# A change to a kernel

A Trainium2 kernel in raw Bass. Each change is traced through the code before it is run; then its result is given, and at the end why.

## The inputs

From the reference program:

~~~python
D_MODEL = 1024
BATCH = 1
SEQ = 512
DEPTH = 2
N_MEM = 256
BLOCK_Q = 128
MIX_WIDTH = D_MODEL
MEM_WIDTH = D_MODEL // 4
MAIN_WIDTH = MIX_WIDTH - MEM_WIDTH
MEM_HEADS = 4
MEM_DIM = MEM_WIDTH // MEM_HEADS
MLA_V = 64
MLA_HEADS = MAIN_WIDTH // MLA_V
MLA_NOPE = 64
MLA_ROPE = 32
MLA_QK = MLA_NOPE + MLA_ROPE
Q_LORA = 384
KV_LORA = 256
ROPE_THETA = 10000.0
MAX_POS_OFFSET = 4096
FOX_DIM = 64
FOX_HEADS = MAIN_WIDTH // FOX_DIM
EPS = 1e-6
N_A = (DEPTH + 1) // 2
N_B = DEPTH // 2
A_IN = Q_LORA + KV_LORA + MLA_ROPE + MEM_WIDTH + MIX_WIDTH
B_IN = 3 * MAIN_WIDTH + FOX_HEADS + MEM_WIDTH + MIX_WIDTH
CHUNK = 64
HGRN_BLOCK = 16
SB_BLOCK = 128
N_EVEN = (DEPTH + 1) // 2
N_ODD = DEPTH // 2
A_HEADS = 4
A_DK = 128
A_DV = 128
A_QK = A_HEADS * A_DK
A_V = A_HEADS * A_DV
B_HEADS = 4
B_HD = 128
B_WIDTH = B_HEADS * B_HD
P_EVEN = 2 * A_QK + 2 * A_V + 3 * B_WIDTH
MIX_EVEN = A_V + B_WIDTH
C_HEADS = 8
C_DQK = 64
C_DV = 128
C_QK = C_HEADS * C_DQK
C_V = C_HEADS * C_DV
def setup_inputs(seed=0):
    out = dict(first_inputs(seed))
    for name, value in second_inputs(seed + 1).items():
        if name != "x":
            out[name + "_2"] = value
    return out
def setup_inputs(seed=0):
    import zlib
    import numpy as np
    out = dict(_drawn_inputs(seed))
    spreads = {}
    factors = {'norm_pre': 2.839,
     'norm_post': 4.898,
     'mem_norm': 8.0,
     'q_norm_a': 6.825,
     'kv_norm_a': 4.431,
     'ada_b_2': 2.892,
     'norm_mix_g_2': 8.0,
     'norm_ffn_g_2': 8.0,
     'hgrn_norm_g_2': 8.0,
     'odd_conv_b_2': 64.0,
     'odd_norm_g_2': 64.0,
     'ffn_conv_b_2': 21.402,
     'final_g_2': 8.195,
     'odd_conv_w_2': 5.505}
    for name, (base, spread) in spreads.items():
        noise = np.random.default_rng([zlib.crc32(name.encode()), seed]).standard_normal(out[name].shape)
        drawn = base * np.exp(spread * noise) if base else spread * noise
        out[name] = jnp.asarray(drawn.astype(out[name].dtype))
    for name, factor in factors.items():
        out[name] = (out[name] * factor).astype(out[name].dtype)
    return out
~~~

## The kernel

This version passes the check below. Parts that the changes do not touch are left out, as marked.

~~~python
from contextlib import ExitStack
import numpy as np
import concourse.bass as bass
from concourse import mybir
P = 128
S = 512
NB = S // P
D = 1024
KT = D // P
M = 256
DEPTH = 2
EPS = 1e-6
HEADS = 12
MEM_HEADS = 4
Q_LORA, KV_LORA, ROPE, NOPE = 384, 256, 32, 64
MLA_SCALE = float(NOPE + ROPE) ** -0.5
HD = 64
MAIN = HEADS * HD
FFN = 2816
FT = FFN // P
VF = (MAIN + HEADS) // 2
FFN_PARTS = [(0, 12), (12, 22)]
HG_HEADS = 4
ML_HEADS = 8
GROUP = 32
RING = 3
SPLIT = 2
BY_GROUP = 5
CHUNK = 256
PIECES = 8
OUT_BY_ACT = ((0, 0), (1, 0), (1, 1), (2, 0), (2, 1))
OUT_ORDER = ((0, 0), (1, 0), (0, 1), (1, 1), (2, 0), (3, 0), (2, 1), (3, 1))
ROT = 6
ADA_UNTIL = (18, 24, 36, 48)
ACC = 3
SUMS = 2 * 32
ALU = mybir.AluOpType
ACT = mybir.ActivationFunctionType
AX_X = mybir.AxisListType.X
F32 = mybir.dt.float32
BF16 = mybir.dt.bfloat16
F32R = mybir.dt.float32r
I32 = mybir.dt.int32
U8 = mybir.dt.uint8
WIDE = [S - P * j for j in range(NB)]
OFF = [0, 512, 896, 1152]
PACK = sum(WIDE)
TRI_BANK = [(0, 0), (1, 0), (2, 0), (2, 256)]
VEC_ROWS = {}
for _tile, _names in enumerate([
        [("c_2", 8), ("norm_pre", 16), ("norm_post", 16), ("mem_norm", 8), ("q_norm_a", 3), ("kv_norm_a", 2),
         ("norm_mix_g_2", 16), ("norm_ffn_g_2", 16), ("hgrn_norm_g_2", 4), ("odd_norm_g_2", 8), ("final_g_2", 8),
         ("odd_conv_b_2", 8), ("hgrn_lb_2", 4)],
        [("ada_b_2", 96), ("odd_conv_w_2", 32)],
        [("ffn_conv_b_2", 44), ("ffn_conv_w_2/0", 66)],
        [("ffn_conv_w_2/1", 66)]]):
    _at = 0
    for _n, _k in _names:
        VEC_ROWS[_n] = (_tile, _at, _k)
        _at += _k
VEC_TILES = 4
SHARED = ((), (1, 3, 5))
SPLIT_AT, _at = {}, 0
for _n, _k in [("mem", 8), ("x_a", 8), ("cq", 3), ("ckv", 2), ("y_a", 8), ("x_b", 8), ("y_b", 8), ("x_even", 8),
               ("y_even", 8), ("u_ffn0", 8), ("x_ffn0", 8), ("ffn0/0", 12), ("ffn0/1", 10), ("u_odd", 8), ("x_odd", 8), ("y_odd", 8),
# ... lines 66 to 91 left out
    before = np.where(t <= s, -1e30, 0.0).astype(np.float32)
    return np.concatenate([c, m.reshape(P, -1), before], axis=1)
def weight_plan(a):
    def k8(name, w, lo, hi):
        v = w.rearrange("(t p) n -> p t n", p=P)
        return [(name, v[:, :, c:min(c + CHUNK, hi)], KT, min(CHUNK, hi - c)) for c in range(lo, hi, CHUNK)]
    def halves(name, w, lo, cols):
        v = w.rearrange("(t p) n -> p t n", p=P)
        return [(name, v[:, t:t + KT // 2, lo:lo + cols], KT // 2, cols) for t in (0, KT // 2)]
    plan = []
    ada = [("ada", c[1], KT, CHUNK) for l in range(DEPTH) for c in k8("ada", a["ada_w_2"][l], 0, 6 * D)]
    def add(chunks, behind=()):
        for n, c in enumerate(chunks):
            plan.append(c)
            for _ in range(behind[n] if n < len(behind) else 0):
                plan.append(ada.pop(0))
    for l in range(DEPTH):
        add(k8("mem.v", a["w_mem_kv"][l], M, 2 * M))
    for l in reversed(range(DEPTH)):
        add(k8("mem.k", a["w_mem_kv"][l], 0, M))
    w = a["w_in_a"][0]
    add(k8("in_a.cq", w, 0, 256) + k8("in_a.cq", w, 256, 512) + k8("in_a.kr", w, 512, 672)
        + k8("in_a.qm", w, 672, 928))
    add(k8("in_a.gate", w, 928, 1952))
    q = a["w_q_up_a"][0].rearrange("(t p) (h n) -> p t h n", p=P, n=NOPE + ROPE)
    add([("q_rope", q[:, :, :, NOPE:], 3, HEADS * ROPE), ("q_nope", q[:, :, 0:6, 0:NOPE], 3, 6 * NOPE),
         ("q_nope", q[:, :, 6:HEADS, 0:NOPE], 3, (HEADS - 6) * NOPE)])
    kv = a["w_kv_up_a"][0].rearrange("(t p) (h n) -> p t h n", p=P, n=NOPE + HD)
    add([("kv_up", kv[:, :, :, 0:NOPE], 2, MAIN), ("kv_up", kv[:, :, :, NOPE:NOPE + HD], 2, MAIN)])
    add(k8("out_a", a["w_out"][0], 0, D), (0, 1, 1, 1))
    w = a["w_in_b"][0]
    gates = 2572
# ... lines 124 to 130 stand in the diff
                          ("vb", 3072, ()), ("ga", 1536, (1, 1))):
        add(halves("even." + name, w, lo, 512) if name == "ia" else k8("even." + name, w, lo, lo + 512), behind)
    add(k8("even_out", a["even_w_out_2"][0], 0, D), (0, 1))
    def ffn(l):
        w = a["ffn_w_in_2"][l]
        v = a["ffn_w_out_2"][l].rearrange("(t p) n -> p t n", p=P)
        for lo, hi in FFN_PARTS:
            pairs = zip(k8(f"ffn{l}.a", w, lo * P, hi * P), k8(f"ffn{l}.g", w, FFN + lo * P, FFN + hi * P))
            for n, (x, g) in enumerate(pairs):
                add([x, g], (0, int(lo + n > 0)) if l == 0 else ())
            half = (hi - lo) // 2
            for c in range(0, D, CHUNK):
                add([(f"ffn{l}.out", v[:, t:t + half, c:c + CHUNK], half, CHUNK) for t in (lo, lo + half)],
                    (0, int(l == 0 and (lo == 0 or c < 3 * CHUNK))))
    ffn(0)
# ... lines 146 to 152 stand in the diff
    return plan
BLOCKS = [(0, 1), (2,), (3,)]
EARLY = {13: (0,), 14: (1,), 15: (2,), 16: (3, 4, 5, 6)}
TURNED = 3
TURN = 13 * P
def turned(h):
    return 3 * P if h < HEADS else S
def applied(pair, part):
    if 2 * pair >= HEADS:
        return (part,)
    return ((0,), (1, 2, 3))[part]
def keys(h, i):
    return (i + 1) * P if h < HEADS else M
def column(h, i):
    return keys(h, 0) if i == 1 else 0
def packed(h, i):
    return P * (i * (i + 1) // 2) if h < HEADS else i * M
class Engine:
    def __init__(self, eng):
        self.eng, self.seen = eng, {}
    def wait_ge(self, sem, value):
        if self.seen.get(sem.name, 0) < value:
            self.eng.wait_ge(sem, value)
            self.seen[sem.name] = value
# ... lines 177 to 187 left out
def two_block_kernel(nc, a, out):
# ... lines 189 to 192 left out
    with ExitStack() as ctx:
# ... lines 194 to 256 left out
        v1 = at("v1", 48, NB, MAIN)
# ... lines 258 to 285 left out
        xo = pair("xo", 0, 16, KT, S)
# ... lines 287 to 293 left out
        og = at("og", 85, KT, S)
# ... lines 295 to 357 left out
        first_tiles = {1: [("fa", 0, 0), ("fa", 0, 1)], 2: [("odd.qk", 0), ("odd.qk", 1)], 3: [("fa", 1, 0), ("fa", 1, 1)]}
# ... lines 359 to 374 left out
        def _(eng):
# ... lines 376 to 435 left out
            def ada_sums(lag):
                while counts["sum"] + 2 <= counts["ada"] - lag:
                    j = counts["sum"]
                    pe.wait_ge(ada_done, j + 2)
                    if j:
                        pe.wait_ge(ada_kept, j // 2)
                    for n in range(2):
                        src = acc[:, (j + n) % ACC, :].rearrange("p (h g c) -> p g h c", h=2, g=NB)
                        for g in range(NB):
                            mm = eng.matmul(mod_bank[g * GROUP:(g + 1) * GROUP, SUMS * n:SUMS * (n + 1)], ones[:, 0:GROUP],
                                            src[:, g], start=True, stop=True, skip_group_check=True)
                    mm.then_inc(ada_summed, 2)
                    counts["sum"] += 2
# ... lines 449 to 518 left out
            def project(stage, nchunks, owner, ready, xs, tok=False, lag=None, fill=0, t=0):
                warm(fill)
                for _ in range(nchunks):
                    m, ws = chunk(stage)
                    cols = ws[0].shape[2]
                    if tok:
                        for b in range(NB):
                            tokens((stage, t, b), owner, ws, slice(0, cols), xs, KT, b, ready)
                        t += 1
                    elif cols == CHUNK:
                        wide([(stage, t), (stage, t + 1)], owner, ws, xs, KT, ready)
                        t += 2
                    else:
                        features((stage, t), owner, ws, slice(0, cols), xs, KT, ready)
                    chunk_done(m)
                    if lag is not None:
                        ada_sums(lag)
            def token_group(stage, g, owner, ready, xs, lag, between=None):
                bs = []
                for half in range(2):
# ... lines 539 to 560 left out
                    ada_sums(lag)
# ... lines 562 to 633 left out
            for c in range(2):
# ... lines 635 to 639 left out
                ada_sums(1)
# ... lines 641 to 647 left out
            ada_sums(1)
# ... lines 649 to 656 left out
            ada_sums(1)
# ... lines 658 to 660 left out
            project("in_a.gate", 4, "act", "x_a", xa, lag=1)
# ... lines 662 to 690 left out
            def attention(l, projected_last):
                def scores(h):
                    if h == HEADS:
                        wait_emptied(pe, (("in_a.qm", "in_b.qm")[l], 1))
# ... lines 695 to 788 left out
                ada_sums(1)
# ... lines 790 to 792 left out
                ada_sums(1)
# ... lines 794 to 797 left out
            def out_first(l):
                stage, ready = ("out_a", "out_b")[l], ("y_a", "y_b")[l]
                for c in range(2, 4):
# ... lines 801 to 807 left out
                    ada_sums(1)
# ... lines 809 to 821 left out
            m, ws = chunk("in_b.gate")
            wide([("in_b.gate", t) for t in range(2)], "dve", ws, xb, KT, "x_b", behind=lambda k: ssq(k, KT))
            chunk_done(m)
            project("in_b.gate", 1, "dve", "x_b", xb, t=2)
# ... lines 826 to 830 left out
            ada_sums(1)
            for g in range(2):
                token_group("in_b.v", g, "act", "x_b", xb, 1)
            project("in_b.qm", 1, "dve", "x_b", xb, lag=1)
            wait_emptied(pe, ("in_b.v", 1, NB - 1))
# ... lines 836 to 839 left out
            project("in_b.gate", 1, "dve", "x_b", xb, lag=1, t=3)
            project("in_b.gate", 2, "dve", "x_b", xb, lag=1, t=4)
            project("in_b.q", 3, "dve", "x_b", xb, lag=1)
            project("in_b.k", 2, "dve", "x_b", xb, lag=1)
            m, ws = chunk("in_b.k")
            features(("in_b.k", 4), "dve", ws, slice(0, P), xb, KT, "x_b")
            def last_keys():
                features(("in_b.k", 5), "dve", ws, slice(P, 2 * P), xb, KT, "x_b")
                chunk_done(m)
                ada_sums(1)
            mark["att1"] = len(released)
            pe.wait_ge(frows_moved, 16 * 2)
            wait_emptied(pe, ("in_b.k", 0))
            attention(1, last_keys)
            out_first(1)
            ada_sums(0)
            for name in ("qa", "fa"):
                project("even." + name, 2, "act", "x_even", xe, lag=1)
            token_group("even.ia", 0, "act", "x_even", xe, 1)
            ada_sums(0)
# ... lines 860 to 941 left out
            def stick_later_keys(h):
                pe.wait_ge(soft_masked, h + 1)
                for j in range(NB):
# ... lines 945 to 950 left out
                    for i in range(j):
                        nb, c0 = TRI_BANK[i]
                        lo = c0 + (j - i) * P
                        mm = eng.matmul(zs[nb][:, lo:lo + WIDE[j]], nones, src, start=False,
# ... lines 955 to 977 left out
            def ga_tile(t):
                if t % 2 == 0:
                    ga_chunk.append(chunk("even.ga"))
                m, ws = ga_chunk[-1]
                features(("even.ga", t), "act", ws, slice(t % 2 * P, (t % 2 + 1) * P), xe, KT, "x_even")
                if t % 2:
                    chunk_done(m)
            zs = [None] * 3
            mark["stick"] = len(released)
            for h in range(HG_HEADS - 1):
                recurrent_output(h)
            stick_scores(0)
            recurrent_output(HG_HEADS - 1)
            wait_emptied(pe, ("even.vb", 1, NB - 1))
            for h in range(HG_HEADS):
                if h == HG_HEADS - 1:
                    for g in range(HG_HEADS):
                        head_scale(g)
                if h:
                    stick_scores(h)
                ga_tile(h)
                if h == 0:
                    head_squares()
# ... lines 1001 to 1007 stand in the diff
                for t in range(2):
                    mm = eng.matmul(b[:, 2 * t:2 * t + 2], shift_acc[:, t * P:(t + 1) * P], ones[:, 0:2],
                                    start=True, stop=True, skip_group_check=True)
                done(mm)
            def first_chunk(j, stage, ready, last, tmp_last):
                shift_at[j] = len(chunks)
                m, ws = chunk(stage)
                us = unscaled[j]
                shift_columns(j)
                places = [reserve() for _ in range(2)]
                for k in range(KT):
                    pe.wait_ge(xl_ready, SPLIT_AT[ready] + k + 1)
                    for t, place in enumerate(places):
                        for i, (a_, b_) in enumerate(((0, 0), (0, 1), (1, 0))):
                            mm = eng.matmul(place[1][:, :], ws[a_][:, k, t * P:(t + 1) * P], us[b_][k],
                                            start=(k == 0 and i == 0), stop=(k == KT - 1 and i == 2))
                        if k == KT - 1:
                            opened_at(place, first_tiles[j][t], "act")
                            done(mm)
                    if k == 1:
                        ssq_summed()
                    if k == 3:
                        norm_spread(last)
# ... lines 1031 to 1033 left out
            def out_second(stage, parts, xs, ready, between=None, pairs=4):
                for c in range(pairs):
# ... lines 1036 to 1070 left out
                    if counts["sum"] < 48:
                        ada_sums(1)
# ... lines 1073 to 1075 left out
            def ffn(l):
                for part, (lo, hi) in enumerate(FFN_PARTS):
                    for t in range(lo, hi, 2):
                        for g, owner in (("a", "act"), ("g", "dve")):
# ... lines 1080 to 1085 left out
                            if l == 0:
                                ada_sums(1)
# ... lines 1088 to 1134 left out
                    for t in range(2):
                        for k in range(kt):
                            mm = products(ws, kt, k, t, half, k == kt - 1)
                            if (half, t, k) == (1, 1, 2):
                                columns(0)
                                turned_out(0, 0)
                                turned_out(1, 0)
                        opened_at(places[2 * half + t], stage + (KT - 2 + t, half), "dve")
                        tile_chunk[-1] = m
                        done(mm)
                        if (half, t) == (1, 0):
                            sums(0)
                chunk_done(m)
                turned_out(0, 1)
                turned_out(1, 1)
                sums(1)
                turned_out(2, 0)
                turned_out(3, 0)
                columns(1)
                turned_out(2, 1)
                turned_out(3, 1)
            ffn(0)
            first_chunk(2, "odd.qk", "u_odd", *used_up("x_odd", 4))
            project("odd.qk", 1, "act", "x_odd", xo, t=2)
# ... lines 1159 to 1165 stand in the diff
            for j in range(NB):
                t = eng.transpose(b[:, j * ML_HEADS:(j + 1) * ML_HEADS], grow[4][0:8, j * P:(j + 1) * P],
                                  ident[0:8, 0:8])
            done(t)
            token_group("odd.v", 1, "act", "x_odd", xo, 1)
            ada_sums(0)
            mark["mlstm"] = len(released)
            def ml_weights(pair):
                for j in range(3):
                    bs = [bank(("qk", 2 * pair + n, j), "dve") for n in range(2)]
                    for i in range(j, NB):
                        nb, c0 = TRI_BANK[i]
                        if nb == j:
                            for n, b in enumerate(bs):
                                rows = slice(64 * n, 64 * n + 64)
                                mm = eng.matmul(b[:, c0:c0 + WIDE[i]], qkc[rows, 4 + pair, i * P:(i + 1) * P],
                                                qkc[rows, pair, i * P:S], start=(c0 == 0), stop=(i == NB - 1 or j < 2),
                                                skip_group_check=True)
                                if i == NB - 1 or j < 2:
                                    done(mm)
            def ml_apply(h):
                W = dec[h % 2]
                bn = bank(("num", h), "act")
                if h == 0:
                    wait_emptied(pe, ("odd.v", 1, NB - 1))
                wait_emptied(pe, ("qk", h, 2))
# ... lines 1192 to 1221 left out
            def og_tile(t):
                if t % 2 == 0:
                    og_chunk.append(chunk("odd.og"))
                m, ws = og_chunk[-1]
                features(("odd.og", t), "act", ws, slice(t % 2 * P, (t % 2 + 1) * P), xo, KT, "x_odd")
# ... lines 1227 to 1249 left out
        def odd_y_of(h):
            return og[:, h, :] if h < 2 else tiles[index[("yb", h)]][3][:, :]
# ... lines 1252 to 1303 left out
        def _(eng):
# ... lines 1305 to 1447 left out
            def attention(l, values_last=None):
                split_weights(mark[f"att{l}"] + 1)
                if l:
                    peek(act, ("in_b.k", 5))
# ... lines 1452 to 1478 left out
            def out_first(l):
# ... lines 1480 to 1500 left out
                if l == 0:
                    split_weights(tile_chunk[index[("in_b.gate", 0)]] + 3)
# ... lines 1503 to 1508 left out
            split_weights(tile_chunk[index[("in_b.gate", 0)]] + 3)
# ... lines 1510 to 1512 left out
            def silu(t):
                split_weights(tile_chunk[index[("in_b.gate", t)]] + 2)
                wait_emptied(act, ("in_b.gate", t))
# ... lines 1516 to 1521 left out
            for b in range(NB):
                empty(("in_b.v", 0, b), v1[:, b, 0:VF], part=(slice(0, P), slice(0, VF)), scale=token_rs[:, b:b + 1])
            for b in range(NB):
                split_weights(tile_chunk[index[("in_b.v", 1, b)]] + 2)
                v = take(act, ("in_b.v", 1, b), "act")
                eng.activation(fcol[:, b, :], v[:, MAIN - VF:VF], ACT.Copy, scale=token_rs[:, b:b + 1])
                eng.activation(v1[:, b, VF:MAIN], v[:, 0:MAIN - VF], ACT.Copy, scale=token_rs[:, b:b + 1]
                               ).then_inc(emptied["act"], 1)
            split_weights(tile_chunk[index[("in_b.qm", 0)]] + 2)
            split_weights(tile_chunk[index[("in_b.gate", 3)]] + 2)
# ... lines 1532 to 1544 left out
            for name in ("in_b.q", "in_b.k"):
# ... lines 1546 to 1706 left out
            def ffn(l):
                for part, (lo, hi) in enumerate(FFN_PARTS):
                    for t0 in range(lo, hi + 1, 2):
                        if t0 == 0:
                            bias_first(2 * l + 1)
                        elif t0 < hi:
                            for t in (t0, t0 + 1):
# ... lines 1714 to 1717 left out
                        if t0 > lo:
                            for t in (t0 - 2, t0 - 1):
                                split_weights(tile_chunk[index[("fg", l, t)]] + (2 if t0 < hi else 3))
                                wait_emptied(act, ("fg", l, t))
                                high(prod[:, t % 2, :], hsp[0][:, t - lo, :])
                        if t0 < hi:
                            split_weights(tile_chunk[index[("fa", l, t0)]] + 3)
                            for t in (t0, t0 + 1):
# ... lines 1726 to 1734 left out
            shift_first(2, 1, 0, xo)
# ... lines 1736 to 1738 left out
            for t in range(2, 4):
                empty(("odd.qk", t), qk_raw[:, t, 3:3 + S])
# ... lines 1741 to 1744 left out
            for t in range(4, KT):
                empty(("odd.qk", t), qk_raw[:, t, 3:3 + S])
# ... lines 1747 to 1768 left out
            for s in range(2):
                for b in range(NB):
# ... lines 1771 to 1775 left out
                    empty(("odd.v", s, b), vo[:, b, S * s:S * (s + 1)])
                    if (s, b) == (1, 0):
                        decays(0)
                if s == 0:
                    split_weights(tile_chunk[index[("odd.v", 0, NB - 1)]] + 2)
                    silu_qk(range(4))
                    split_weights(tile_chunk[index[("odd.v", 0, NB - 1)]] + 3)
                    silu_qk(range(4, KT))
            split_weights(mark["mlstm"] + 2)
            def og_gate(t):
                empty(("odd.og", t), og[:, t, :], ACT.Sigmoid)
# ... lines 1787 to 1819 left out
        def _(eng):
# ... lines 1821 to 1832 left out
            def ada_steps(count):
                for _ in range(count):
                    j = used["ada"]
                    n = ada_at[j]
                    w = ring[:, n % RING, :].rearrange("p (t n) -> p t n", t=KT)
                    dve.wait_ge(cs_ready, 1)
                    dve.wait_ge(landed[n % RING], landing[n])
                    keep_sums(j - 1)
                    s = acc[:, j % ACC, :]
                    chain.link(eng.tensor_scalar(s, w[:, 0, :], cs[:, 0:1], None, ALU.mult))
                    for k in range(1, KT):
                        ins = eng.scalar_tensor_tensor(out=s, in0=w[:, k, :], scalar=cs[:, k:k + 1], in1=s,
                                                       op0=ALU.mult, op1=ALU.add)
                        if k < KT - 1:
                            chain.link(ins)
                        else:
                            ins.then_inc(ada_done, 1)
                    used["ada"] += 1
# ... lines 1851 to 1893 left out
            def low(src, dst, shift=None):
                used["x"] += 1
                dve.wait_ge(xh_ready, used["x"])
                hi, lo = dst
                hi = hi.bitcast(F32)
                if shift is None:
                    eng.tensor_tensor(lo, src, hi, ALU.subtract).then_inc(xl_ready, 1)
                else:
                    eng.scalar_tensor_tensor(out=lo, in0=src, scalar=shift, in1=hi, op0=ALU.add, op1=ALU.subtract
# ... lines 1903 to 1932 left out
            def low_memory(n, hi, lo):
                dve.wait_ge(mem_high, n + 1)
                eng.tensor_tensor(lo, ring[:, n % RING, :], hi.bitcast(F32), ALU.subtract).then_inc(mem_low, 1)
# ... lines 1936 to 2054 left out
            def out_first(l):
                low(gate[:, KT - 1, :], (ys[0][:, KT - 1, :], ys[1][:, KT - 1, :]))
                for pair in range(3):
                    ada_steps(1)
                    add_squares(pair)
                inverse(3, D, squares=2)
                rs = root_of(used["norm"] - 1)
                for t in range(KT + 2 if l == 0 else KT + 1):
                    if t < KT:
                        eng.tensor_tensor(o1[:, t, :], o1[:, t, :], rs[:, :], ALU.mult).then_inc(post_scaled, 1)
                    if l == 0 and t >= 2:
                        used["x"] += 1
                        dve.wait_ge(xh_ready, used["x"])
                        eng.scalar_tensor_tensor(out=xb[1][:, t - 2, :], in0=x[:, t - 2, :], scalar=vec("norm_pre", KT + t - 2),
                                                 in1=xb[0][:, t - 2, :].bitcast(F32), op0=ALU.mult, op1=ALU.subtract
                                                 ).then_inc(xl_ready, 1)
                    if 1 <= t <= KT and t - 1 not in SHARED[l]:
                        dve.wait_ge(post_scaled, l * KT + t)
                        eng.tensor_tensor(x[:, t - 1, :], x[:, t - 1, :], o1[:, t - 1, :], ALU.add
                                          ).then_inc(x_added, 1)
            out_first(0)
            inverse(KT, D)
            def scaled_rows(key, dst, part=slice(0, P), scale=None):
                b = tiles[index[key]][3][part, :]
                if scale is None:
                    return eng.tensor_tensor(dst, b, rows_rs[part, :], ALU.mult)
                return eng.scalar_tensor_tensor(out=dst, in0=b, scalar=scale, in1=rows_rs[part, :], op0=ALU.mult, op1=ALU.mult)
            def empty_scaled(key, dst, part=slice(0, P)):
                take(dve, key, "dve")
                scaled_rows(key, dst, part).then_inc(emptied["dve"], 1)
# ... lines 2085 to 2091 stand in the diff
            fr = [frow[0:HEADS, n, :] for n in range(6)]
            for t in range(2):
                empty_scaled(("in_b.qm", t), qm[:, t, :])
            empty(("f",), fr[0], (slice(0, HEADS), slice(0, S)))
            chain.link(eng.memset(fr[5], 1.0))
            for t in range(3, KT):
                if t % 2 == 0:
                    ada_steps(1)
                empty_scaled(("in_b.gate", t), gate[:, t, :])
                if t == 3:
                    log_sigmoid(fr[0], fr[1], fr[2], f_log)
                    chain.link(eng.tensor_tensor_scan(fr[3], fr[5], fr[2], 0.0, ALU.mult, ALU.add))
                    eng.tensor_scalar(fr[4], fr[3], -1.0, None, ALU.mult).then_inc(frows_ready, 1)
            def empty_heads(name, t, dst, scale):
                take(dve, (name, t), "dve")
                scaled_rows((name, t), dst[0:HD, 2 * t, :], slice(0, HD), scale)
                scaled_rows((name, t), dst[0:HD, 2 * t + 1, :], slice(HD, P), scale).then_inc(emptied["dve"], 1)
            mask_row()
            for name, dst, scale in (("in_b.q", qf, HD ** -0.5), ("in_b.k", kf, 1.0)):
                if dst is kf:
                    dve.wait_ge(frows_moved, 16 * 2)
                for t in range(6):
                    if t % 2 == 0:
                        ada_steps(1)
                    if (name, t) != ("in_b.k", 5):
                        empty_heads(name, t, dst, scale)
            attention(1, lambda: empty_heads("in_b.k", 5, kf, 1.0))
            out_first(1)
            def modulation(l, half):
                n = 2 * l + half
                cols = slice(24 * n, 24 * n + 24)
                keep_sums(ADA_UNTIL[n])
                dve.wait_ge(ada_kept, ADA_UNTIL[n] // 2)
                chain.link(eng.tensor_tensor(mod[:, cols], mod[:, cols], vecs[:, P + 24 * n:P + 24 * n + 24], ALU.add))
                tile, row, _ = VEC_ROWS[("norm_mix_g_2", "norm_ffn_g_2")[half]]
                g = vecs[:, tile * P + row + 8 * l:tile * P + row + 8 * l + 8]
                eng.scalar_tensor_tensor(out=gmod[:, n, :], in0=mod[:, 24 * n + 8:24 * n + 16], scalar=1.0, in1=g,
                                         op0=ALU.add, op1=ALU.mult).then_inc(mod_ready, 1)
                dve.wait_ge(mod_ready, n + 1)
            modulation(0, 0)
# ... lines 2132 to 2135 left out
            def low_unscaled(j, t):
                used["x"] += 1
                dve.wait_ge(xh_ready, used["x"])
                hi, lo = unscaled[j][0][t], unscaled[j][1][t]
                eng.scalar_tensor_tensor(out=lo, in0=x[:, t, :], scalar=gmod[:, j, t:t + 1], in1=hi.bitcast(F32),
# ... lines 2141 to 2150 left out
                                                   scalar=mod[:, c + k:c + k + 1], in1=partial, op0=ALU.mult, op1=ALU.add)
                    if k < KT - 1:
                        chain.link(ins)
                    else:
                        ins.then_inc(shift_summed, 1)
            def modulated_behind(j, l, part, dst):
                low_unscaled(j, KT - 1)
                inverse(3, D, squares=2)
                empty(("shift", j), shift_cols, (slice(0, P), slice(0, 4)))
                rs = root_of(used["norm"] - 1)
                c = 48 * l + 8 * part
                def scale_first():
                    for t in range(2):
                        wait_emptied(dve, first_tiles[j][t])
                        eng.tensor_tensor(first_dst[j][t], first_dst[j][t], rs[:, :], ALU.mult).then_inc(first_scaled, 1)
                split_normed(rs, [gmod[:, j, t:t + 1] for t in range(KT)], [ssq_bank[:, :], peek(dve, ("tmp", j))[:, :]], dst,
                             [mod[:, c + t:c + t + 1] for t in range(KT)], scale_first)
            modulated(0, 0, 0, tmp_e, xe)
            tile, row, _ = VEC_ROWS["hgrn_lb_2"]
            lb_in = vecs[:, tile * P + row:tile * P + row + 4]
            eng.tensor_tensor(lbt[:, 0, :], lb_in, lb_in, ALU.subtract).then_inc(lb_diff, 1)
            dve.wait_ge(lb_exp, 1)
            chain.link(eng.reciprocal(lbt[:, 2, :], lbt[:, 1, :]))
            chain.link(eng.tensor_tensor(lbt[:, 2, :], lbt[:, 1, :], lbt[:, 2, :], ALU.mult))
# ... lines 2175 to 2181 stand in the diff
                        wait_emptied(dve, last + (h,))
                    b = take(dve, key + (h,), "dve")
                    mk = masks[:, n * P:(n + 1) * P].unsqueeze(1).to_broadcast([P, NB, P])
                    eng.copy_predicated(at_d[:, h, :].rearrange("p (b t) -> p b t", b=NB), mk,
                                        b[:, :].rearrange("p (b t) -> p b t", b=NB)).then_inc(emptied["dve"], 1)
            def halves(v, half):
                u = v[:].rearrange("p h (n two m) -> p (h n) two m", two=2, m=half)
                return u[:, :, 0, :], u[:, :, 1, :]
            def level(n):
                half = 1 << n
                X = hx[n % 2]
                xl, xr = halves(X, half)
                kl, _ = halves(hk, half)
                _, qr = halves(hq, half)
                pbl, _ = halves(pb, half)
                _, pfr = halves(pf, half)
                if n >= 2:
                    peek(dve, ("lv", n - 2, HG_HEADS - 1))
                chain.step(eng.tensor_tensor(xl, kl, pbl, ALU.mult))
                eng.tensor_tensor(xr, qr, pfr, ALU.mult).then_inc(hx_ready, 1)
            def double(n):
                half = 1 << n
                u = pf[:].rearrange("p h (n two m) -> p (h n) two m", two=2, m=half)
                v = pb[:].rearrange("p h (n two m) -> p (h n) two m", two=2, m=half)
# ... lines 2206 to 2239 left out
                eng.scalar_tensor_tensor(out=hk[:, h, :], in0=b[:, :], scalar=vec("hgrn_norm_g_2", h),
                                         in1=hk[:, h, :], op0=ALU.mult, op1=ALU.mult).then_inc(emptied["dve"], 1)
            def head_output(h):
                wait_emptied(dve, ("hr", h))
                dve.wait_ge(ga_silu, 1)
                eng.tensor_tensor(y2[:, h, :], y2[:, h, :], hk[:, h, :], ALU.mult).then_inc(y_heads, 1)
            def softplus(h):
                dve.wait_ge(soft_log, h + 1)
                if h >= 1:
                    dve.wait_ge(stick_sums, h)
                for j in range(3):
                    b = peek(dve, ("z", h, j))
                    peek(dve, ("ho", HG_HEADS - 1))
                    n = S if j == 0 else 384
                    c = slice(OFF[j], OFF[j] + n)
                    ins = eng.scalar_tensor_tensor(out=soft[:, c], in0=b[:, 0:n], scalar=0.0, in1=lnb[:, c],
                                                   op0=ALU.max, op1=ALU.add)
                ins.then_inc(soft_ready, 1)
            softplus(0)
            head_variances()
            ada_steps(1)
            softplus(1)
            ada_steps(1)
# ... lines 2263 to 2268 stand in the diff
            def out_second(stage, l, part, summed=True, steps=(), count=KT, behind=None):
                for t in range(count):
                    ada_steps(steps.count(t))
                    if behind is not None and t == KT - 2:
                        shift_product(*behind)
                    b = take(dve, stage + (t,), "dve")
                    col = 48 * l + 8 * part + t
                    eng.scalar_tensor_tensor(out=x[:, t, :], in0=b[:, :], scalar=mod[:, col:col + 1],
                                             in1=x[:, t, :], op0=ALU.mult, op1=ALU.add).then_inc(emptied["dve"], 1)
                    if summed and t % 2 and t < KT - 2:
                        add_squares(t // 2)
                    if behind is not None:
                        for u in (t - 1, t) if t % 2 and t < KT - 2 else (t,) if t == KT - 2 else ():
                            low_unscaled(behind[0], u)
            lows(y2, ye, KT)
            out_second(("even_out",), 0, 2, steps=(2,), behind=(1, 0, 3))
            modulated_behind(1, 0, 3, xf)
            def ffn(l):
                name = f"ffn_conv_w_2/{l}"
                dve.wait_ge(pads, l + 1)
                def convolve(t):
                    i = l * FT + t
                    if t < 2:
                        dve.wait_ge(first_biased, 4 * l + t + 1)
                    else:
                        wait_emptied(dve, ("fa", l, t))
                    if i >= 2:
                        dve.wait_ge(gelu_ready, i - 1)
                    r, u = a_raw[t % 2], conv[t % 2][:]
                    chain.link(eng.tensor_scalar(u, r[:, 0:S], vec(name, t), vec("ffn_conv_b_2", FT * l + t),
                                                 ALU.mult, ALU.add))
                    chain.link(eng.scalar_tensor_tensor(out=u, in0=r[:, 1:1 + S], scalar=vec(name, FT + t),
                                                        in1=u, op0=ALU.mult, op1=ALU.add))
                    eng.scalar_tensor_tensor(out=u, in0=r[:, 2:2 + S], scalar=vec(name, 2 * FT + t), in1=u,
                                             op0=ALU.mult, op1=ALU.add).then_inc(conv_ready, 1)
                for part, (lo, hi) in enumerate(FFN_PARTS):
                    for t0 in range(lo, hi + 1, 2):
                        if t0 < hi:
# ... lines 2307 to 2314 stand in the diff
                            for t in (t0 - 2, t0 - 1):
                                low(prod[:, t % 2, :], (hsp[0][:, t - lo, :], hsp[1][:, t - lo, :]))
                        if t0 < hi:
                            for t in (t0, t0 + 1):
                                b = take(dve, ("fg", l, t), "dve")
                                dve.wait_ge(gelu_ready, l * FT + t + 1)
# ... lines 2321 to 2326 stand in the diff
                stage = ("ffn1.out", 1)
                def residual(t, half):
                    b = take(dve, stage + (t, half), "dve")
                    toks = slice(half * M, (half + 1) * M)
                    col = 48 + 8 * 5 + t
                    eng.scalar_tensor_tensor(out=x[:, t, toks], in0=b[:, 0:M], scalar=mod[:, col:col + 1],
                                             in1=x[:, t, toks], op0=ALU.mult, op1=ALU.add).then_inc(emptied["dve"], 1)
                def variance(half):
                    rows = slice(half * 2 * GROUP, (half + 1) * 2 * GROUP)
                    dve.wait_ge(end_sums, half + 1)
                    eng.tensor_scalar(var[rows, 0, :], ssq_bank[rows, 0:P], 1.0 / D, EPS, ALU.mult, ALU.add
                                      ).then_inc(end_var, 1)
                def inverse_columns(half):
                    dve.wait_ge(end_columns, half + 1)
                    c = slice(2 * half, 2 * half + 2)
                    eng.reciprocal(token_rs[:, c], mod_bank[:, c]).then_inc(end_inverse, 1)
                def out_tile(j, f):
                    b = take(dve, ("out", j, f), "dve")
                    dve.wait_ge(end_rs, j // 2 + 1)
                    eng.tensor_scalar(out_tok[:, j, f * S:(f + 1) * S], b[:, :], token_rs[:, j:j + 1], None, ALU.mult
                                      ).then_inc(emptied["dve"], 1)
                residual(KT - 2, 0)
                residual(KT - 1, 0)
                residual(KT - 2, 1)
# ... lines 2351 to 2359 left out
            modulated_behind(2, 1, 0, xo)
            def wcol(k, t):
                return vec("odd_conv_w_2", KT * k + t)
            def convolve_qk(t):
                if t < 2:
                    dve.wait_ge(first_biased, 2 + t + 1)
                else:
                    wait_emptied(dve, ("odd.qk", t))
                u = qkc[:, t, :]
                chain.link(eng.tensor_scalar(u, qk_raw[:, t, 0:S], wcol(0, t), vec("odd_conv_b_2", t),
                                             ALU.mult, ALU.add))
                for k in range(1, 4):
                    ins = eng.scalar_tensor_tensor(out=u, in0=qk_raw[:, t, k:k + S], scalar=wcol(k, t), in1=u,
                                                   op0=ALU.mult, op1=ALU.add)
                    if k < 3:
                        chain.link(ins)
                    else:
                        ins.then_inc(qk_conv, 1)
            dve.wait_ge(qk_pads, 1)
            for t in range(4):
                convolve_qk(t)
            gr = [g[0:8, :] for g in grow]
            dve.wait_ge(gates_moved, 16)
            log_sigmoid(gr[1], gr[2], gr[3], g_log)
            chain.link(eng.memset(floors, 1.0))
            chain.link(eng.memset(gr[2], 1.0))
            chain.link(eng.tensor_tensor_scan(gr[6], gr[2], gr[3], 0.0, ALU.mult, ALU.add))
            eng.tensor_tensor(gr[4], gr[0], gr[6], ALU.subtract).then_inc(grows_ready, 1)
            dve.wait_ge(grows_ready, 1)
            chain.link(eng.tensor_tensor_scan(gr[5], gr[2], gr[4], 0.0, ALU.mult, ALU.max))
            eng.tensor_tensor(gr[6], gr[6], gr[5], ALU.add).then_inc(m_ready, 1)
# ... lines 2391 to 2398 stand in the diff
            ada_steps(1)
            modulation(1, 1)
            dve.wait_ge(floor_rows, 1)
            eng.tensor_scalar(floors, floors, EPS, None, ALU.mult).then_inc(floor_rows, 1)
            for pair in range(ML_HEADS // 2):
                dve.wait_ge(dec_masked, 2 * pair + 2)
                for j in range(3):
                    for h in (2 * pair, 2 * pair + 1):
                        W = dec[h % 2]
                        b = take(dve, ("qk", h, j), "dve")
                        n = S if j == 0 else 384
                        c = slice(OFF[j], OFF[j] + n)
                        eng.scalar_tensor_tensor(out=W[:, c], in0=b[:, 0:n], scalar=64.0 ** -0.5, in1=W[:, c],
                                                 op0=ALU.mult, op1=ALU.mult).then_inc(emptied["dve"], 1)
            ds, rs = den_sq, head_rs
            dve.wait_ge(den_squared, 1)
            dve.wait_ge(floor_rows, 2)
            chain.link(eng.scalar_tensor_tensor(out=ds, in0=ds, scalar=EPS, in1=floors, op0=ALU.mult, op1=ALU.max))
            dve.wait_ge(ms_summed, ML_HEADS)
            chain.link(eng.scalar_tensor_tensor(out=mod_bank[:, P:2 * P], in0=mod_bank[:, 0:P], scalar=1.0 / P, in1=ds,
                                                op0=ALU.mult, op1=ALU.add))
            chain.link(eng.transpose(rs, mod_bank[:, P:2 * P]))
            u = heads_of(rs, ML_HEADS)
            eng.reciprocal(u, u).then_inc(ml_var, 1)
            for h in range(ML_HEADS + 1):
                if h < ML_HEADS:
                    b = peek(dve, ("yb", h))
                    dve.wait_ge(gated, h + 1)
                    eng.scalar_tensor_tensor(out=odd_y_of(h), in0=b[:, :], scalar=vec("odd_norm_g_2", h),
                                             in1=og[:, h, :], op0=ALU.mult, op1=ALU.mult).then_inc(odd_y, 1)
# ... lines 2429 to 2435 left out
        def _(eng):
# ... lines 2437 to 2535 left out
            low_weights(tile_chunk[index[("odd.qk", KT - 1)]] + 2)
            pool.wait_ge(m_ready, 1)
            eng.dma_start(maxima, grow[5][0:ML_HEADS, :]).then_inc(maxima_stored, 16)
            low_weights(tile_chunk[index[("odd.v", 0, NB - 1)]] + 1)
# ... lines 2540 to 2542 left out
            low_weights(tile_chunk[index[("odd.v", 1, 0)]] + 1)
# ... lines 2544 to 2547 left out
            def gate_head(h):
                wait_emptied(pool, ("num", h))
                wait_emptied(pool, ("odd.og", h))
                eng.tensor_tensor(og[:, h, :], og[:, h, :], ho[:, h, :], ALU.mult).then_inc(gated, 1)
# ... lines 2552 to 2576 left out
~~~

## The check

Each version is built for the chip and then run in the instruction-level simulator with its race detector on. The run must end, and the outputs must be finite and agree with the reference within bounds. A version can fail by a data race, a semaphore race, a deadlock, NaN or inf, wrong values, a read of memory that it has not written, or a refusal by the build. The simulator fills memory that was never written with NaN and refuses most reads of bytes that still belong to an earlier tile.

## Change 1, to the kernel above

~~~diff
--- before.py
+++ after.py
@@ -124,7 +124,7 @@
     add(k8("in_b.gate", w, gates, gates + CHUNK) + k8("in_b.gate", w, gates + CHUNK, gates + 3 * P))
     add(halves("in_b.v", w, 2 * MAIN, VF) + halves("in_b.v", w, 2 * MAIN + VF, VF) + k8("in_b.qm", w, 2316, 2572)
         + k8("in_b.gate", w, gates + 3 * P, gates + 4 * P) + k8("in_b.gate", w, gates + 4 * P, gates + D)
-        + k8("in_b.q", w, 0, MAIN) + k8("in_b.k", w, MAIN, 2 * MAIN), 5 * (1,) + (0,) + 8 * (1,))
+        + k8("in_b.q", w, 0, MAIN) + k8("in_b.k", w, MAIN, 2 * MAIN), 3 * (1,) + 3 * (0,) + 8 * (1,))
     add(k8("out_b", a["w_out"][1], 0, D), (0, 1, 1, 1))
     w = a["even_w_in_2"][0]
     for name, lo, behind in (("qa", 0, (0, 1)), ("fa", 512, (1, 1)), ("ia", 1024, (1, 1)), ("qb", 2048, ()), ("kb", 2560, ()),
@@ -146,7 +146,7 @@
     w = a["odd_w_in_2"][0]
     add(k8("odd.qk", w, 0, 512) + k8("odd.gates", w, 3008, 3088) + k8("odd.qk", w, 512, 1024)
         + halves("odd.v", w, 1024, 512) + halves("odd.v", w, 1536, 512)
-        + k8("odd.og", w, 2048, 3072), 3 * (0,) + (1, 0) + 3 * (1,))
+        + k8("odd.og", w, 2048, 3072), 3 * (0,) + 6 * (1,))
     assert not ada
     add(k8("odd_out", a["odd_w_out_2"][0], 0, D))
     ffn(1)
@@ -1001,7 +1001,7 @@
                 if h >= 1:
                     stick_apply(h - 1)
                 stick_later_keys(h)
-                ada_sums(1)
+                ada_sums(int(h != 2))
             def shift_columns(j):
                 b = bank(("shift", j), "dve")
                 pe.wait_ge(shift_summed, j)
@@ -1159,7 +1159,7 @@
             m, ws = chunk("odd.gates")
             features(("og_rows",), "act", ws, slice(0, 80), xo, KT, "x_odd")
             chunk_done(m)
-            project("odd.qk", 2, "act", "x_odd", xo, t=4)
+            project("odd.qk", 2, "act", "x_odd", xo, lag=1, t=4)
             token_group("odd.v", 0, "act", "x_odd", xo, 1)
             pe.wait_ge(grows_ready, 1)
             b = bank(("gcol",), "dve")
@@ -2085,7 +2085,7 @@
             wait_emptied(dve, ("rs", 5))
             for t in range(3):
                 empty_scaled(("in_b.gate", t), gate[:, t, :])
-            ada_steps(5)
+            ada_steps(3)
             def log_sigmoid(z, t, lf, s_log):
                 dve.wait_ge(s_log, 1)
                 chain.link(eng.scalar_tensor_tensor(out=lf, in0=z, scalar=0.0, in1=t, op0=ALU.min, op1=ALU.subtract))
@@ -2175,7 +2175,6 @@
             chain.link(eng.tensor_tensor(lbt[:, 2, :], lbt[:, 2, :], lbt[:, 2, :], ALU.subtract))
             eng.tensor_scalar(lbt[:, 3, :], lbt[:, 2, :], -1.0, 1.0, ALU.mult, ALU.add).then_inc(lb_ready, 1)
             ada_steps(5)
-            modulation(0, 1)
             def masked(key, n, last=None):
                 for h in range(HG_HEADS):
                     if last is not None:
@@ -2263,6 +2262,7 @@
             softplus(2)
             for h in range(HG_HEADS):
                 head_norm(h)
+            modulation(0, 1)
             softplus(3)
             for h in range(HG_HEADS):
                 head_output(h)
@@ -2307,8 +2307,6 @@
                             convolve(t0)
                             convolve(t0 + 1)
                             if l == 0:
-                                if t0 == lo + 4 and part == 1:
-                                    modulation(1, 0)
                                 if t0:
                                     ada_steps(1)
                         if t0 > lo:
@@ -2321,6 +2319,8 @@
                                 dve.wait_ge(xl_ready, used["x"])
                                 eng.tensor_tensor(prod[:, t % 2, :], b[:, :], gel[t % 2][:], ALU.mult
                                                   ).then_inc(emptied["dve"], 1)
+                    if part == 1 and l == 0:
+                        modulation(1, 0)
                     out_second((f"ffn{l}.out", part), l, 5, part == 1, () if l else ((0, 2, 4, 6), (0, 2, 4))[part],
                                KT - 2 if part and l else KT, (2, 1, 0) if part and l == 0 else None)
             def out_halves():
@@ -2391,8 +2391,7 @@
             ada_steps(1)
             for t in range(4, KT):
                 convolve_qk(t)
-                if t in (4, 6):
-                    ada_steps(1)
+                ada_steps(1)
             b = take(dve, ("gcol",), "dve")
             eng.tensor_scalar(ngcol.rearrange("p a b -> p (a b)"), b[:, 0:NB * ML_HEADS], -1.0, None, ALU.mult
                               ).then_inc(emptied["dve"], 1)
~~~

### Trace

1. The hunks in order.
   - `in_b.v` group of the plan: `5 * (1,) + (0,) + 8 * (1,)` becomes `3 * (1,) + 3 * (0,) + 8 * (1,)`. This alters the order of chunks in `ring` (RING = 3).
   - `odd` group of the plan: `3 * (0,) + (1, 0) + 3 * (1,)` becomes `3 * (0,) + 6 * (1,)`.
   - PE, stick loop: `ada_sums(1)` becomes `ada_sums(int(h != 2))`. It touches `mod_bank`, `ada_done`, `ada_kept` and `ada_summed`.
   - PE, second `odd.qk` project: gains `lag=1`.
   - DVE, `in_b.gate`: `ada_steps(5)` becomes `ada_steps(3)`. It touches `acc` (ACC = 3) and `ada_done`.
   - DVE: `modulation(0, 1)` moves from before `masked` to after the `head_norm` loop. It touches `mod`, `gmod` and `mod_ready`.
   - DVE, `ffn(0)`: `modulation(1, 0)` moves from inside part 1 to the end of part 1, before `out_second`.
   - DVE, `convolve_qk`: an `ada_steps(1)` after each of t = 4..7, instead of t = 4 and 6 only.

2. Plan totals. The `in_b` list has 2+2 `in_b.v` halves, 1 `qm`, 1 gate, 2 gates, 3 `q` and 3 `k`, which is 14 chunks. Before, 5+8 = 13 ada chunks stood behind them; now 3+8 = 11. The odd list has 2+1+2+4+4 = 13 chunks; before, 1+3 = 4 ada chunks; now 6. The change is -2 and +2, so `assert not ada` still holds.

3. DVE totals. In `in_b` the passing code takes 5, then 2 (`t % 2 == 0` for t = 4, 6), then 3 for `in_b.q` and 3 for `in_b.k`: 13. The new code takes 3+2+3+3 = 11. In odd the passing code takes 1+2+1 = 4 and the new code 1+4+1 = 6. Both agree with step 2, so each ada chunk has one consumer.

4. Does PE count an ada chunk when it stands behind the current chunk, or only at the next one? The body of `chunk` is left out. In the passing code `ia` has `(1, 1)`, and the `ada_sums(0)` after its token group must reach 24 for the old early `modulation(0, 1)`. The 24th ada chunk stands behind the last `ia` half, which suggests counting at once. The new `ada_sums(int(h != 2))` fits that too: `ga_tile(2)` takes the second `ga` chunk, and lag 0 then gives 24.

5. Odd part. With 42 ada chunks before it, the order is qk2, A42, qk3, A43, v0, A44, v1, A45, v2, A46, v3, A47. Can DVE wait on PE while PE waits on DVE? `keep_sums(j - 1)` has its body left out; taken as keeping complete pairs, A45 needs 44 sums. PE makes them by the end of the first `odd.v` group, waiting for `ada_done` 44, that is A42 and A43. Those run before t = 4 and after t = 4, without needing the later sums. A47 needs 46 sums, which need A44 and A45, both earlier on DVE. Counted as in step 4, the `ada_sums(0)` after the second group reaches 48. No cycle appears on the printed lines; the weight splits between are left out in part.

6. Moved `modulation(0, 1)`. It waits for `ADA_UNTIL[1]` = 24. The number of DVE steps before its new place has to be counted from the start. The plan has no ada chunk before `out_a`, whose `(0, 1, 1, 1)` gives 3, matched by the three `ada_steps(1)` of `out_first(0)`. Next come 11 for `in_b`, then 3 for `out_b` (`(0, 1, 1, 1)`), matched by `out_first(1)`. That is 17. `ada_steps(5)` covers qa 1, fa 2 and ia 2: 22. The two `ada_steps(1)` around `softplus(1)` cover the two behind `ga`: 24. The move therefore fits its count, and on DVE its `gmod[:, 1]` is first needed by `low_unscaled(1, ...)` in the later `out_second`. This place closes.

7. Moved `modulation(1, 0)`. It needs 36. From 24: `even_out` gives 1 (`steps=(2,)`), 25. In `ffn(0)` part 0, t0 = 2, 4, 6, 8, 10 give 5, then `(0, 2, 4, 6)` gives 4: 34. In part 1, t0 = 12, 14, 16, 18, 20 give 5: 39. At the new place 39 steps have been issued and 36 are wanted. The old place at t0 = 16 had 36 (2 + 34) before that trip's own step; under the new plan it would have had only 34 + 2 = 36 as well. In either place the count suffices.

8. The figure of 17 from step 6 raises a question one modulation earlier: what does `modulation(0, 0)` wait for? It stands directly after `out_first(1)` and the definition, and its lines are `keep_sums(ADA_UNTIL[n])` and `dve.wait_ge(ada_kept, ADA_UNTIL[n] // 2)`. `ADA_UNTIL = (18, 24, 36, 48)` is not altered by any hunk. The wait is for `ada_kept` >= 9.

9. Before the change DVE had issued 3+13+3 = 19 steps here, so 18 was reachable: PE's pair with j = 16 waits `pe.wait_ge(ada_done, j + 2)`, 18, and 19 were available. Could left-out code hide further DVE steps? The passing plan has exactly 19 ada chunks up to `out_b`, and the printed steps account for 19, with the following `ada_steps(5)` accounting for qa, fa and ia. Later totals (24, 36, 48) also match. An extra step would take an ada chunk still further along the plan, so none is hidden.

10. After the change 17 steps are issued, indices 0..16, and `ada_done` stops at 17. The ninth pair (16, 17) needs step 17, whose chunk stands behind the second `even.qa` chunk. That step is the first of `ada_steps(5)`, issued on DVE after `modulation(0, 0)` and after `modulated(0, 0, 0, tmp_e, xe)`. The Trainium skill page on PSUM says that the VectorE queue is strict FIFO, so DVE cannot reach it past the blocked wait.

11. PE side: `ada_sums(0)` after `out_first(1)` tests 16 + 2 <= 17, which is false, so `ada_summed` stays at 16. Next, `project("even.qa", ..., "x_even", xe)` needs `xe`, which is scaled only after `modulation(0, 0)`. Even if PE went on to the fa chunk, its `ada_done` wait for 18 would be met only by DVE. Only the columns 0..23 are used by this modulation, which is 12 chunks, but the emitted wait is 9 pairs, not 6.

12. Could the left-out `keep_sums` satisfy `ada_kept` 9 without the pair? PE's `pe.wait_ge(ada_kept, j // 2)` pairs one increment with two sums, and `ada_summed` rises by 2 per pair, so the ninth increment belongs to sums 16 and 17. Their data need `ada_done` 18. The count does not admit a ninth.

13. Weighing: totals, the odd part and the two moved modulations balance, but the group of two ada chunks taken from `in_b` leaves 17 before a wait for 18. DVE is expected to stop in `modulation(0, 0)`, with PE behind it waiting for `x_even`. It holds on every schedule and comes before any changed code of the even or odd stages. A deadlock is forecast.

Verdict before the run: it deadlocks (chance of passing: 4 in 100).

### Result

The version deadlocked.

~~~text
DeadlockException: Deadlock detected!
simulate(): machine quiescent with 30 timeline(s) still parked — deadlock:
  core 0 I-11159: parked on SemWait { wait: SyncWait { sync_type: semaphore, id: 119, ant_name: Some("inverse_ready"), wait_mode: sem_ge_imm, wait_value: Some(8), wait_reg: None }, receive_overhead_ns: 8 }
  core 0 I-13509: parked on SemWait { wait: SyncWait { sync_type: semaphore, id: 130, ant_name: Some("ada_summed"), wait_mode: sem_ge_imm, wait_value: Some(18), wait_reg: None }, receive_overhead_ns: 7 }
  core 0 I-15708: parked on SemWait { wait: SyncWait { sync_type: semaphore, id: 133, ant_name: Some("mod_ready"), wait_mode: sem_ge_imm, wait_value: Some(1), wait_reg: None }, receive_overhead_ns: 8 }
  core 0 I-3363: parked on SemWait { wait: SyncWait { sync_type: semaphore, id: 120, ant_name: Some("rstd_ready"), wait_mode: sem_ge_imm, wait_value: Some(8), wait_reg: None }, receive_overhead_ns: 29 }
[cut]
~~~

## Trying a fix

Steps 8 to 10 found it: `ada_summed` 18 in the message is the ninth pair that `ADA_UNTIL[0]` demands, and `mod_ready` 1 is its consequence. Sixteen sums are reachable there; the modulation reads only twelve chunks, so 16 suffices and keeps the new plan.

~~~diff
--- before.py
+++ after.py
@@ -32,5 +32,5 @@
 OUT_ORDER = ((0, 0), (1, 0), (0, 1), (1, 1), (2, 0), (3, 0), (2, 1), (3, 1))
 ROT = 6
-ADA_UNTIL = (18, 24, 36, 48)
+ADA_UNTIL = (16, 24, 36, 48)
 ACC = 3
 SUMS = 2 * 32
~~~

`modulation(0, 0)` then needs `ada_done` 16 of 17 steps, and `ada_kept` 8. The pair 16, 17 follows at the first `even.fa` chunk, before `keep_sums(18)` in step 19. Sums reach 22 after `even.ia`, 24 at h = 2, 38 before `modulation(1, 0)` and 48 in odd. The remaining risk is a left-out use of `ADA_UNTIL`, or a weight split in the odd part that the first deadlock hid; both look small. Chance of passing: 88 in 100.

The patched version passed the check.

The pass confirms that a threshold of 16 removes the deadlock and that no second fault shows in this check; it was not run on a chip. The patch cures the fault and keeps every line of the change, and the twelve chunks that `modulation(0, 0)` reads are still summed first. The thresholds 24, 36 and 48 need no mending. The forecast's counts lean in part on left-out bodies such as `chunk` and `keep_sums`.

## Why change 1 failed

The rule comes from the code: a wait must not ask for more increments than the instructions able to run before it can give. PE sums in pairs, `while counts["sum"] + 2 <= counts["ada"] - lag`, so an odd number of steps rounds down. Before the change the longer `ada_steps(5)` gave 19 steps, just enough for the pair 16, 17 with the lag of 1 in `out_first(1)`. A chip would stop too: the wait is part of the program and nothing earlier can meet it. That is not run.

The trace in hindsight. The forecast was right, and steps 8 to 10 decided it.

Step 8 is incomplete: it names "`dve.wait_ge(ada_kept, ADA_UNTIL[n] // 2)`" as the wait, while the park is likely inside the `keep_sums` call that it also quotes. The shortage is the same.

Step 4 guessed how PE counts a chunk, since `chunk` is left out, and steps 5 and 12 leaned on `keep_sums`, also left out. The pass of the patched version, which keeps all hunks, shows no deadlock at the places that steps 4 to 7 weigh; it tests no hunk alone.

Step 7 has one false figure. In the passing code the old place of `modulation(1, 0)` at t0 = 16 had 38 steps before it (19 + 5 + 2 + 1 + 9 + 2), not 36; only the new plan brings it down to 36. The forecast does not rest on that figure.

To carry over. When a change moves work units later in a plan, recount the units issued before each threshold such as `ADA_UNTIL`, rounding down to the consumer's group size, even where the constant is not in the diff.
